# A change to a kernel

A Trainium2 kernel in Tile. Each change is traced through the code before it is run; then its result is given, and at the end why.

## The inputs

From the reference program:

~~~python
D_MODEL = 1024
BATCH = 1
SEQ = 128
DEPTH = 2
DEC_BATCH = 1
DEC_SEQ = 256
PAST_LEN = 128
GRID_W = 64
N_MIXERS = 2
N_S5_LAYERS = (DEPTH + 1) // 2
N_LRU_LAYERS = DEPTH // 2
S5_GROUP = 16
S5_GROUPS = D_MODEL // S5_GROUP
S5_STATE = 64
LRU_WIDTH = D_MODEL
LRU_BLOCKS = 16
LRU_BLOCK = LRU_WIDTH // LRU_BLOCKS
LRU_C = 8.0
CONV_W = 4
CONV_LEFT = 2
D_FF = 2816
ALPHA = (2.0 * DEPTH) ** 0.25
BETA = (8.0 * DEPTH) ** -0.25
LN_EPS = 1e-5
F32 = jnp.float32
kernel_name = "hybrid_s5_rglru_macaron_diffusion_step"
~~~

The reference program's inputs, by name, type and shape:

~~~text
x_prompt: float32 [1, 128, 1024]
x_sample: float32 [1, 256, 1024]
c: float32 [1, 1024]
state_s5: float32 [1, 1, 2, 2, 64, 64]
state_lru: float32 [1, 1, 2, 1024]
c_ctx: float32 [1024]
ada_w: float32 [2, 1024, 9216]
ada_b: float32 [2, 9216]
ln_g: float32 [2, 3, 1024]
ln_b: float32 [2, 3, 1024]
ffn_w_up: float32 [2, 2, 1024, 5632]
ffn_w_down: float32 [2, 2, 2816, 1024]
s5_w_in: float32 [1, 1024, 1024]
s5_a_re: float32 [1, 2, 64, 64]
s5_a_im: float32 [1, 2, 64, 64]
s5_log_dt: float32 [1, 2, 64]
s5_b_re: float32 [1, 64, 64, 16]
s5_b_im: float32 [1, 64, 64, 16]
s5_c_re: float32 [1, 64, 16, 64]
s5_c_im: float32 [1, 64, 16, 64]
s5_d: float32 [1, 1024]
s5_w_glu: float32 [1, 1024, 2048]
lru_w_in: float32 [1, 1024, 2048]
lru_conv_w: float32 [1, 4, 1024]
lru_conv_b: float32 [1, 1024]
lru_w_a: float32 [1, 2, 16, 64, 64]
lru_b_a: float32 [1, 2, 1024]
lru_w_x: float32 [1, 2, 16, 64, 64]
lru_b_x: float32 [1, 2, 1024]
lru_lambda: float32 [1, 2, 1024]
lru_w_out: float32 [1, 1024, 1024]
~~~

## The kernel

This version passes the check below. Parts that the changes do not touch are left out, as marked.

~~~python
from contextlib import ExitStack
import numpy as np
import concourse.bass as bass
from concourse import mybir
F32 = mybir.dt.float32
F32R = mybir.dt.float32r
I32 = mybir.dt.int32
ET = mybir.EngineType
AF = mybir.ActivationFunctionType
OP = mybir.AluOpType
PSUM = bass.MemoryType.PSUM
DRAM = bass.MemoryType.DRAM
D = 1024
NP, NS = 128, 256
N = NP + NS
KT = 8
FT = 22
ALPHA = 4.0 ** 0.25
EPS = 1e-5
Q = 8
NC_ = 49
ADA_BUFS = 3
ADA_VEC = [(0, 2, 2)] + [(1, s, kind) for s in range(3) for kind in range(3) if s < 2 or kind == 2]
# ... lines 24 to 29 stand in the diff
    ps, n = t.ap[0]
    n = n if np_ is None else np_
    return bass.AP(t.tensor, t.offset + p0 * ps + off, [[ps, n]] + [list(d) for d in dims])
def backbone(ctx, tc, a, o):
    nc = tc.nc
    V, S, G, PE = nc.vector, nc.scalar, nc.gpsimd, nc.tensor
    def pool(name, bufs=1, **k):
        return ctx.enter_context(tc.tile_pool(name=name, bufs=bufs, **k))
    def phase(st, name, side="left"):
        return st.enter_context(tc.tile_pool(name=name, bufs=1, side=side, reuse_waits="tile"))
    const = pool("const")
    rawp = pool("raw", 7)
    hip = pool("hi", 5)
    lop = pool("lo", 5)
    adp = pool("ada")
    evp = pool("ev", 2)
    act = pool("act")
    scr = pool("scr", 2)
    sml = pool("sml", 2)
    dram = pool("dram", space=DRAM)
    mmp = pool("mm", 6, space=PSUM)
    aux = pool("aux", 2, space=PSUM)
    def psum():
        return mmp.tile([128, 512], F32, name="mm", tag="mm")
    def psaux():
        return aux.tile([128, 512], F32, name="aux", tag="aux")
# ... lines 56 to 62 stand in the diff
            mod[l, s] = const.tile([128, 3, KT, 2], F32, name=f"mod{l}{s}")
    def ada_chunks():
        for l in range(2):
            for s in range(3):
                groups = [[(0, tp), (1, tp)] for tp in range(4)] if (l, s) == (0, 0) else \
                    [[(kind, tp) for tp in range(4)] for kind in (0, 1)]
                for group in groups + [[(2, tp) for tp in range(4)]]:
                    if (l, s, group[0][0]) in ADA_VEC:
                        vec_todo.extend((l, s, group[0][0], t) for t in range(KT))
                        continue
                    for j in range(len(group)):
                        for kh in range(2):
                            yield l, s, group, j, kh
    vec_todo = []
    ada_todo = list(ada_chunks())
    ada_loaded = []
# ... lines 79 to 83 left out
    def ada_room(pool, bufs):
        assert not any(x[2] for x in ada_loaded)
        ada_extra[:] = pool, bufs, 0
    def ada_load(cap=99, q=nc.gpsimd):
        while ada_todo and len(ada_loaded) < min(cap, ADA_BUFS + ada_extra[1]):
            extra = ada_extra[2] < ada_extra[1]
            pool = ada_extra[0] if extra else adp
            w = pool.tile([128, 4, 256], F32, name="adaw", tag="adaw", bufs=ada_extra[1] if extra else ADA_BUFS)
            ada_extra[2] += extra
            c = ada_todo.pop(0)
            l, s, group, j, kh = c
            kind, tp = group[j]
            q.dma_start(w, a["ada_w"][l, s, kind * 4 + tp, kh])
            ada_loaded.append((c, w, extra))
# ... lines 98 to 103 stand in the diff
            if kh == 0:
                if flush:
                    ada_flush(bank)
                ada_acc[0] = bank()
            acc = ada_acc[0]
            for q in range(4):
                PE.matmul(acc[32 * q:32 * q + 32, :256], cond[:, kh * 4 + q, 6 - 2 * j:38 - 2 * j], w[:, q, :],
                          start=kh == 0, stop=kh == 1, tile_position=(0, 32 * q))
            if load:
                ada_load()
            if kh == 1:
                if j == 0:
                    ada_acc[1] = evp.tile([128, 256], F32, name="adae", tag="adae")
                    S.activation(ada_acc[1], acc[:, :256], AF.Copy)
# ... lines 118 to 121 left out
    def vec_pool():
        st = ExitStack()
        vec[3] = vp = phase(st, "vec")
        vec[:2] = vp.tile([128, 2, D], F32, name="cb"), vp.tile([128, 256], mybir.dt.bfloat16, name="dump")
        nc.sync.dma_start(vec[0], bass.AP(a["condr"].tensor, 0, [[0, 128], [1, 2 * D]]))
        S.activation(vec[0], vec[0], AF.Silu)
        return st
    def ada_vec():
        if not vec_todo:
            return
        l, s, kind, t = vec_todo.pop(0)
# ... lines 133 to 159 left out
    def ada_need(l, s, kinds=(0, 1, 2), tps=range(4)):
        while True:
# ... lines 162 to 166 left out
            elif any((l, s, *x) in need for p in ada_pend for x in p[2] if p[:2] == (l, s)) or not ada_loaded:
                ada_flush()
            else:
                ada_fill(load=ada_extra[0] is None)
                if ada_extra[0] is not None:
                    ada_load(len(ada_loaded) + len(ada_todo) - 64, q=nc.sync)
    def load_const(name):
        t = const.tile(list(a[name].shape), F32, name="c_" + name)
        nc.sync.dma_start(t, a[name])
        return t
    fst = ExitStack()
    ada_room(phase(fst, "ada0"), 6)
# ... lines 179 to 185 stand in the diff
            nc.sync.dma_start(r[:, k, :], a["x"][k])
    load_x(0, 1)
    posr = load_const("posr")
    zero = const.tile([1, 32], F32R, name="zero")
    G.memset(zero.bitcast(F32), 0.0)
    omean = const.tile([128, 1], F32, name="omean")
    G.memset(omean, 1.0 / D)
    hh = act.tile([128, KT, 392], F32R, name="hh")
    hl = act.tile([128, KT, 392], F32R, name="hl")
    lag = const.tile([128, 6, KT], F32, name="lag")
    lab = const.tile([128, 6, KT], F32, name="lab")
    def fetched(src, n):
        raw = rawp.tile([128, 1024], F32, name="raw", tag="raw")
        nc.sync.dma_start(raw[:, :n], src)
        return raw
    def split_raw(raw, n, E=S):
        hi = hip.tile([128, 1024], F32R, name="hi", tag="hi")
        lo = lop.tile([128, 1024], F32R, name="lo", tag="lo")
        if E is S:
            S.activation(hi[:, :n], raw[:, :n], AF.Copy)
        else:
            E.tensor_copy(hi[:, :n], raw[:, :n])
        V.tensor_tensor(lo[:, :n], raw[:, :n], hi[:, :n], op=OP.subtract)
        return hi, lo
    def stream(src, n):
        return split_raw(fetched(src, n), n)
# ... lines 212 to 216 left out
    def load_pairs(srcs):
        return [[stream(src[:, kh * 1024:kh * 1024 + 1024], 1024) for src in srcs] for kh in range(2)]
    def pairs(w, n, xh, xl, at={}):
        ps = [(psum(), psum()) for _ in w[0]]
        for k in range(KT):
            if k in at:
                at[k]()
            for i, t in enumerate(w[k // 4]):
                for ag in range(2):
                    mm3(ps[i][ag][:, :n], t, k % 4 * 256 + ag * 128, xh[:, k, :n], xl[:, k, :n], k == 0, k == KT - 1)
        return ps
    def load_singles(srcs):
        return [stream(src, 1024) for src in srcs]
    def singles(w, n, xh, xl, at={}):
        ps = [psum() for _ in w]
        for k in range(KT):
            if k in at:
                at[k]()
# ... lines 235 to 237 left out
    def params(i, t0=0, t1=KT, out=None):
        m = mod[divmod(i, 3)]
        if out is None:
            out = (sml.tile([128, KT, 2], F32, name="gs", tag="gs"), sml.tile([128, KT, 2], F32, name="bs", tag="bs"))
        gs, bs = out[0][:, t0:t1], out[1][:, t0:t1]
        V.tensor_scalar(gs, m[:, 1, t0:t1], 1.0, None, op0=OP.add)
        if i > 0:
            bc = lambda t: vw(t, (i - 1) * KT + t0, [[1, t1 - t0], [0, 2]])
            V.tensor_tensor(bs, gs, bc(ln_b), op=OP.mult)
            V.tensor_tensor(bs, bs, m[:, 0, t0:t1], op=OP.add)
            V.tensor_tensor(gs, gs, bc(ln_g), op=OP.mult)
# ... lines 249 to 251 left out
    def split_act(src, k, n):
        S.activation(hh[:, k, :n], src, AF.Copy)
        V.tensor_tensor(hl[:, k, :n], src, hh[:, k, :n], op=OP.subtract)
    def modulate(k, gs, bs):
        h = wtile()
        for c0, c1, g in COLS:
            S.activation(h[:, c0:c1], r[:, k, c0:c1], AF.Identity, bias=bs[:, k, g:g + 1], scale=gs[:, k, g:g + 1])
        split_act(h, k, N)
    class Norm:
        def __init__(self, i):
# ... lines 262 to 266 left out
            if i < 5:
                ada_need(*divmod(i + 1, 3), kinds=(0, 1))
                self.gs, self.bs = params(i + 1)
                pp = phase(self.st, f"pre{i}", side="right")
                self.ph = pp.tile([128, KT, NX], F32R, name="ph")
                self.pl = pp.tile([128, KT, NX], F32R, name="pl")
                for j, t in enumerate((self.gs, self.bs)):
                    hi, lo = (x[:, :, N + 2 * j:N + 2 * j + 2] for x in (self.ph, self.pl))
                    S.activation(hi, t, AF.Copy)
                    V.tensor_tensor(lo, t, hi, op=OP.subtract)
        def add(self, m):
            s1, s2 = self.sums
            if m == 0:
                V.tensor_copy(s1, r[:, 0, :])
                S.activation(s2, r[:, 0, :], AF.Square)
            else:
                sq = wtile()
                S.activation(sq, r[:, m, :], AF.Square)
                if self.i == 5 and m == KT - 1:
                    self.last = [(r[:, m, :], sq)]
                    return
                V.tensor_tensor(s1, s1, r[:, m, :], op=OP.add)
                V.tensor_tensor(s2, s2, sq, op=OP.add)
# ... lines 290 to 296 stand in the diff
            w = [load(srcs[j:j + n]) for j in range(0, len(srcs), n)]
            ps = group(w[0], NX, self.ph, self.pl, {4: self.stats})
            for j, x in enumerate(w[1:]):
                ps = ps + group(x, NX, self.ph, self.pl, {} if j else {2: self.spread})
            nxt = load(then)
            self.rest()
            return ps, nxt
        def stats(self):
            st = psaux()
            terms = [self.sums, *self.last]
            PE.matmul(st[:, 0:6], vw(zero, 0, [[0, 128]]), zero[:, 0:6], start=True, stop=False)
            for e, t in enumerate(terms):
# ... lines 309 to 312 left out
            t = lambda n, w=3: sml.tile([128, w], F32, name=n, tag=n)
            mv, t3, nv, yn = t("mv", 6), t("t3"), t("nv"), t("yn", 6)
            y3, nm = yn[:, 0:3], yn[:, 3:6]
            E = V if self.i == 5 else G
            S.activation(mv, st[:, 0:6], AF.Copy)
            E.tensor_tensor(t3, mv[:, 0:3], mv[:, 0:3], op=OP.mult)
            E.tensor_tensor(t3, mv[:, 3:6], t3, op=OP.subtract)
            E.tensor_scalar(t3, t3, 0.0, EPS, op0=OP.max, op1=OP.add)
            E.tensor_scalar(nv, t3, -0.5, None, op0=OP.mult)
            E.tensor_scalar(y3.bitcast(I32), t3.bitcast(I32), -0.5, float(0x5F3759DF), op0=OP.mult, op1=OP.add)
            for _ in range(3):
                E.tensor_tensor(t3, y3, y3, op=OP.mult)
                E.tensor_tensor(t3, t3, nv, op=OP.mult)
                E.tensor_scalar(t3, t3, 1.5, None, op0=OP.add)
                E.tensor_tensor(y3, t3, y3, op=OP.mult)
            E.tensor_scalar(nm, mv[:, 0:3], -1.0, None, op0=OP.mult)
            E.tensor_tensor(nm, nm, y3, op=OP.mult)
            hi, lo = (sml.tile([128, 6], F32R, name=n, tag=n) for n in ("sthi", "stlo"))
            E.tensor_copy(hi, yn)
            E.tensor_tensor(lo, yn, hi, op=OP.subtract)
            self.stat = hi, lo
        def spread(self):
            self.rs = scr.tile([128, N], F32, name="rs", tag="rs", bufs=1)
            self.ms = scr.tile([128, N], F32, name="ms", tag="ms", bufs=1)
            for j, dst in enumerate((self.rs, self.ms)):
# ... lines 338 to 342 left out
                S.activation(dst, ps[:, :N], AF.Copy)
        def rest(self):
            i = self.i
            for k in range(KT):
                V.tensor_tensor(r[:, k, :], r[:, k, :], self.rs, op=OP.mult)
                V.tensor_tensor(r[:, k, :], r[:, k, :], self.ms, op=OP.add)
                modulate(k, self.gs, self.bs)
                G.tensor_scalar(r[:, k, :], r[:, k, :], lag[:, i, k:k + 1], lab[:, i, k:k + 1],
                                op0=OP.mult, op1=OP.add)
        def final(self):
            i = self.i
            on = {k: G if k in (2, 5) else V for k in range(KT)}
            scale = lambda k: on[k].tensor_tensor(r[:, k, :], r[:, k, :], self.rs, op=OP.mult)
            with tc.manual_schedule(engines={ET.DVE, ET.Activation, ET.Pool}):
                scale(0)
                scale(2)
                scale(1)
                for k in (0, 1, 3, 2, 4, 6, 5, 7):
                    if k > 2:
                        scale(k)
                    on[k].tensor_tensor(r[:, k, :], r[:, k, :], self.ms, op=OP.add)
                    S.activation(r[:, k, :], r[:, k, :], AF.Identity, bias=ln_b[:, i, k:k + 1],
                                 scale=ln_g[:, i, k:k + 1])
                    nc.sync.dma_start(o["y"][k], r[:, k, :])
        def apply(self, ps):
            gw = sml.tile([128, 4], F32, name="gw", tag="gw", bufs=4)
# ... lines 369 to 371 left out
            for c0, c1, g in COLS:
                V.scalar_tensor_tensor(t[:, c0:c1], self.ms[:, c0:c1], gw[:, g:g + 1], t[:, c0:c1],
# ... lines 374 to 377 left out
    def ffn(i, splits, prev, side, before_last=None, first=None):
# ... lines 379 to 381 left out
        gate = sml.tile([128, KT, 2], F32, name="gate", tag="gate")
        nf0 = sum(splits[:1])
        zs = []
        def finish(z):
            zh = zp.tile([128, N], F32R, name="zh", tag="zh", bufs=max(splits))
            zl = zp.tile([128, N], F32R, name="zl", tag="zl", bufs=max(splits))
            S.activation(zh, z, AF.Copy)
            V.tensor_tensor(zl, z, zh, op=OP.subtract)
            zs.append((zh, zl))
        def evac(pa, pg):
            sl = scr.tile([128, N], F32, name="sl", tag="sl")
            z = wtile()
            S.activation(sl, pg[:, :N], AF.Silu)
            V.tensor_tensor(z, sl, pa[:, :N], op=OP.mult)
            finish(z)
        def evac_pre(pa, pg):
# ... lines 398 to 400 left out
            for c0, c1, g in COLS:
                S.activation(sl[:, c0:c1], tg[:, c0:c1], AF.Silu, bias=bg[g])
            for c0, c1, g in COLS:
                V.scalar_tensor_tensor(ta[:, c0:c1], ta[:, c0:c1], ba[g], sl[:, c0:c1], op0=OP.add, op1=OP.mult)
            finish(ta)
        with ExitStack() as st:
            f0 = 0
            up = lambda f: a["up"][l, s, f]
            for si, nf in enumerate(splits):
                zs.clear()
                f = f0
                if si == 0:
                    if prev is None:
                        f = 3
                        pss = first(lambda kh: [stream(up(j)[:, kh * 1024:kh * 1024 + 1024], 1024) for j in range(f)])
                        zp = phase(st, f"z{i}")
                        for ps in pss:
                            evac(*ps)
                    else:
                        zp = phase(st, f"z{i}")
                        f = 2
                        pss, w = prev.pre(load_pairs, pairs, [up(j) for j in range(f)], 1, [up(f)])
                        for ps in pss:
                            evac_pre(*ps)
                        prev.close()
# ... lines 426 to 432 stand in the diff
                    G.tensor_scalar(gate, mod[l, s3][:, 2], 0.5, None, op0=OP.mult)
                if si == last:
                    if before_last is not None:
                        before_last()
                    norm = Norm(i)
                for m in range(KT):
                    ps = psum()
                    ws = [stream(a["down"][l, s, m, :, (f0 + k0) * 128:(f0 + min(k0 + 8, nf)) * 128],
                                 (min(k0 + 8, nf) - k0) * 128) for k0 in range(0, nf, 8)]
                    for k in range(nf):
                        if k in (0, 3, 6):
                            side()
                        mm3(ps[:, :N], ws[k // 8], k % 8 * 128, zs[k][0], zs[k][1], k == 0, k == nf - 1)
                    for c0, c1, g in COLS:
                        V.scalar_tensor_tensor(r[:, m, c0:c1], ps[:, c0:c1], gate[:, m, g:g + 1], r[:, m, c0:c1],
                                               op0=OP.mult, op1=OP.add)
                    if si == last:
                        norm.add(m)
                f0 += nf
        return norm
# ... lines 453 to 461 left out
    def vexp(out, x, k, p):
        V.tensor_scalar(x, x, -87.0, 88.0, op0=OP.max, op1=OP.min)
        V.tensor_scalar(k, x, 1.4426950408889634, MAGIC, op0=OP.mult, op1=OP.add)
        V.tensor_scalar(k, k, MAGIC, None, op0=OP.subtract)
# ... lines 466 to 471 left out
        V.tensor_tensor(p, p, x, op=OP.mult)
        V.tensor_tensor(p, p, x, op=OP.mult)
        V.tensor_tensor(p, p, x, op=OP.add)
        V.tensor_scalar(p, p, 1.0, None, op0=OP.add)
        V.tensor_scalar(k, k, MAGIC + 127.0, None, op0=OP.add)
        V.tensor_scalar(k.bitcast(I32), k.bitcast(I32), 23, None, op0=OP.logical_shift_left)
        V.tensor_tensor(out, p, k, op=OP.mult)
    def s5_tables(gp_):
# ... lines 480 to 485 left out
        are, aim, ldt = par[:, 0:64], par[:, 64:128], par[:, 128:192]
        dt, mag, ang, kq, rr, z, sn, cs, t0, t1 = [gp_.tile([128, 64], F32, name=f"s5t{j}") for j in range(10)]
        vexp(dt, ldt, t0, t1)
        V.tensor_tensor(z, dt, are, op=OP.mult)
        vexp(mag, z, t0, t1)
        V.tensor_tensor(ang, dt, aim, op=OP.mult)
        yield
        V.tensor_scalar(t0, ang, 2.0 / np.pi, MAGIC, op0=OP.mult, op1=OP.add)
        V.tensor_scalar(kq, t0, MAGIC, None, op0=OP.subtract)
# ... lines 495 to 497 left out
        V.tensor_tensor(z, rr, rr, op=OP.mult)
        V.tensor_scalar(t0, z, -1.9515295891e-4, 8.3321608736e-3, op0=OP.mult, op1=OP.add)
        V.tensor_tensor(t0, t0, z, op=OP.mult)
        V.scalar_tensor_tensor(t0, t0, -1.6666654611e-1, z, op0=OP.add, op1=OP.mult)
        V.tensor_tensor(t0, t0, rr, op=OP.mult)
        V.tensor_tensor(sn, t0, rr, op=OP.add)
        V.tensor_scalar(t0, z, 2.443315711809948e-5, -1.388731625493765e-3, op0=OP.mult, op1=OP.add)
        V.tensor_tensor(t0, t0, z, op=OP.mult)
        V.scalar_tensor_tensor(t0, t0, 4.166664568298827e-2, z, op0=OP.add, op1=OP.mult)
        V.tensor_tensor(t0, t0, z, op=OP.mult)
        V.scalar_tensor_tensor(t0, z, -0.5, t0, op0=OP.mult, op1=OP.add)
        V.tensor_scalar(cs, t0, 1.0, None, op0=OP.add)
        V.tensor_scalar(t0, kq, 0.25, -0.375, op0=OP.mult, op1=OP.add)
        V.tensor_scalar(t0, t0, MAGIC, None, op0=OP.add)
        V.tensor_scalar(t0, t0, MAGIC, None, op0=OP.subtract)
        V.scalar_tensor_tensor(kq, t0, -4.0, kq, op0=OP.mult, op1=OP.add)
        V.tensor_scalar(t0, kq, 2.0, None, op0=OP.is_equal)
        V.tensor_scalar(t1, kq, 0.0, None, op0=OP.is_equal)
        V.tensor_tensor(t1, t1, t0, op=OP.subtract)
        V.tensor_scalar(t0, kq, 3.0, None, op0=OP.is_equal)
        V.tensor_scalar(ang, kq, 1.0, None, op0=OP.is_equal)
        V.tensor_tensor(ang, ang, t0, op=OP.subtract)
        V.tensor_tensor(rr, sn, t1, op=OP.mult)
        V.tensor_tensor(z, cs, ang, op=OP.mult)
        V.tensor_tensor(rr, rr, z, op=OP.add)
        V.tensor_tensor(z, cs, t1, op=OP.mult)
        V.tensor_tensor(t0, sn, ang, op=OP.mult)
        V.tensor_tensor(z, z, t0, op=OP.subtract)
        pw = gp_.tile([128, 2, 9, 64], F32, name="s5pw", tag="gch", bufs=2)
        G.memset(pw[:, 0, 0, :], 1.0)
        G.memset(pw[:, 1, 0, :], 0.0)
# ... lines 529 to 533 left out
        def cmul(outr, outi, ar, ai, br, bi, dims):
# ... lines 535 to 537 left out
            V.tensor_tensor(outr, p[0], p[1], op=OP.subtract)
# ... lines 539 to 541 left out
        for h in (1, 2, 4):
            P = lambda ri, e: vw(pw, ri * 576 + e * 64, [[64, h], [1, 64]])
            B = lambda ri: vw(pw, ri * 576 + h * 64, [[0, h], [1, 64]])
            cmul(P(0, h + 1), P(1, h + 1), P(0, 1), P(1, 1), B(0), B(1), [[64, h], [1, 64]])
        V.tensor_tensor(t0, are, are, op=OP.mult)
        V.tensor_tensor(t1, aim, aim, op=OP.mult)
        V.tensor_tensor(t0, t0, t1, op=OP.add)
# ... lines 549 to 551 left out
        V.tensor_tensor(t0, mag, are, op=OP.mult)
        V.tensor_tensor(t1, ang, aim, op=OP.mult)
        V.tensor_tensor(t0, t0, t1, op=OP.add)
        V.tensor_tensor(sn, t0, dt, op=OP.mult)
        V.tensor_tensor(t0, ang, are, op=OP.mult)
        V.tensor_tensor(t1, mag, aim, op=OP.mult)
        V.tensor_tensor(t0, t0, t1, op=OP.subtract)
        V.tensor_tensor(cs, t0, dt, op=OP.mult)
# ... lines 560 to 565 left out
        for ri in range(2):
# ... lines 567 to 570 left out
            G.memset(pg[0:64, ri, 9], 0.0)
            G.memset(pg[64:128, ri, 0], 0.0)
        yield
        def build_e(ch):
# ... lines 575 to 580 left out
            G.memset(bb[:, :, 64:80], 0.0)
# ... lines 582 to 584 left out
            cmul(ov(0), ov(1), qv(sn), qv(cs), bv(0), bv(1), [[16, 4], [1, 16]])
            E = gp_.tile([128, 4, 2, 128], F32, name="s5E", tag="ech")
            pv = lambda ri: vw(pe, ri * 512 + g0, [[1, 4], [64, 8], [0, 16]])
            bv = lambda ri: vw(bb, ri * 80, [[16, 4], [0, 8], [1, 16]])
            ov = lambda ri: vw(E, ri * 128, [[256, 4], [16, 8], [1, 16]])
            cmul(ov(0), ov(1), pv(0), pv(1), bv(0), bv(1), [[128, 4], [16, 8], [1, 16]])
            return bc, ncr, bb, E
        def build_g(ch, bc, ncr):
# ... lines 593 to 600 left out
            V.tensor_tensor(ov(0), p[0], p[1], op=OP.subtract)
            p = vw(tq, 0, [[160, 4], [16, 10], [1, 16]])
            G.tensor_tensor(ov(1), cv(ncr, 0), pv(1), op=OP.mult)
            G.tensor_tensor(p, cv(bc, 3), pv(0), op=OP.mult)
            G.tensor_tensor(ov(1), ov(1), p, op=OP.subtract)
            nc.gpsimd.dma_start(gd[ch].rearrange("p (b c) -> p b c", c=128), vw(Gt, 16, [[160, 8], [1, 128]]))
            return Gt
        def store_e(ch, E):
            eo = gp_.tile([128, 1024], F32, name="s5eo", tag="eo")
            for j in range(2):
                pt = psum()
                for b in range(4):
                    PE.transpose(pt[:, b * 128:b * 128 + 128], E[:, j * 2 + b // 2, b % 2, :], ident)
                S.activation(eo[:, j * 512:j * 512 + 512], pt, AF.Copy)
                yield
            nc.gpsimd.dma_start(etd[ch], eo)
        def taps(ch, bb, Gt):
            kx = (psum(), psum())
            for ri in range(2):
                for d in range(2):
                    for q in range(4):
                        PE.matmul(kx[d][32 * q:32 * q + 32, 0:128], bb[64 * d:64 * d + 64, ri, q * 16:q * 16 + 32],
                                  Gt[64 * d:64 * d + 64, q, ri, 32 * d:32 * d + 128],
                                  start=ri == 0, stop=ri == 1, tile_position=(64 * d, 32 * q))
            ks = gp_.tile([128, 240], F32, name="s5ks", tag="ks")
            S.activation(ks[:, 0:128], kx[1][:, 0:128], AF.Copy)
            S.activation(ks[:, 128:240], kx[0][:, 16:128], AF.Copy)
            V.tensor_tensor(ks[:, 112:128], ks[:, 112:128], kx[0][:, 0:16], op=OP.add)
            V.scalar_tensor_tensor(ks[:, 112:128], mask, dsk[:, ch:ch + 1], ks[:, 112:128], op0=OP.mult, op1=OP.add)
            nc.gpsimd.dma_start(kd[ch * 128:ch * 128 + 128], ks)
        cur = build_e(0)
        Gt = build_g(0, *cur[:2])
        for _ in range(5):
            yield
        for ch in range(16):
            yield from store_e(ch, cur[3])
            nxt = build_e(ch + 1) if ch < 15 else None
            yield
            taps(ch, cur[2], Gt)
            yield
            if nxt:
                Gt = build_g(ch + 1, *nxt[:2])
            cur = nxt
            yield
        for s in range(Q):
            nc.gpsimd.dma_start(td[16 * s:16 * s + 16],
                                kd.rearrange("(g j) c -> j g c", j=32)[0:16, :, (7 - s) * 16:(7 - s) * 16 + 128])
        yield
    gen = [None]
    def beside(slots, n, soon=0, nvec=0):
        c = [0, 0]
        n += nvec
        def side():
            c[0] += 1
            if gen[0] is None and c[0] > slots:
                return
            if c[1] < n and (c[0] * n >= (c[1] + 1) * slots or c[1] < soon and c[0] % 2 == 0):
                c[1] += 1
                (ada_vec if c[1] <= nvec else ada_fill)()
            elif gen[0] is not None:
                with tc.high_priority(offset=-120):
                    next(gen[0], None)
        return side
    est = ExitStack()
    early = []
    def s5(i, prev):
        l, s3 = divmod(i, 3)
        with ExitStack() as st:
            sa = phase(st, "s5a")
            Ut = sa.tile([128, 64 * NC_ + 16], F32, name="s5U")
            G.memset(Ut[:, 64 * NC_:], 0.0)
# ... lines 672 to 679 left out
            def proj(h, pre, before_last=None):
                if pre:
                    ps, nxt[0] = prev.pre(load_singles, singles, [sin(j) for j in range(4)], 2, [sin(4), sin(5)])
                else:
                    ps = singles(nxt[0], N, hh, hl) + singles(load_singles([sin(6), sin(7)]), N, hh, hl)
                for m in range(4 * h, 4 * h + 4):
                    j = m % 4
                    stg = stage()
                    G.memset(stg[:, :, 16:17], 0.0)
# ... lines 689 to 695 left out
                    if pre:
                        S.activation(stg[:, :, 17:49], ins, AF.Identity, bias=b[1])
                    else:
                        S.activation(stg[:, :, 17:49], ins, AF.Copy)
# ... lines 700 to 706 left out
            with ExitStack() as st2:
# ... lines 708 to 711 left out
                G.memset(sb[:, 0], 0.0)
                def on_act(o, i):
                    S.activation(o, i, AF.Copy)
                def inputs(b):
                    if b < 4:
                        et = early[b]
                    else:
                        et = rawp.tile([128, 1024], F32, name="raw", tag="raw")
# ... lines 720 to 727 left out
                    src = lambda c0, n, d: vw(px, c0, [[2 * CP, 4], [CP, 2], [1, n]], 64 * d, 64)
# ... lines 729 to 733 left out
                def steps(E, g0, n):
                    for k in range(32):
                        f0, ns = (k, 2) if k < 16 else (17 + k, 1)
                        av = lambda j: vw(a8, j * 128 + g0, [[0, ns], [64, 2], [1, n]])
                        sv = lambda o, d: vw(sb, f0 * 128 + g0 + o, [[17 * 128, ns], [d, 2], [1, n]])
                        new = wtile if E is V else (lambda: sp.tile([128, 4 * n], F32, name="s5p", tag="p", bufs=2))
                        p1, p2 = (vw(new(), 0, [[2 * n, ns], [n, 2], [1, n]]) for _ in range(2))
                        yield E.tensor_tensor(p1, av(0), sv(0, 64), op=OP.mult)
                        yield E.tensor_tensor(p2, av(1), sv(64, -64), op=OP.mult)
                        yield E.tensor_tensor(sv(128, 64), sv(128, 64), p1, op=OP.add)
                        yield E.tensor_tensor(sv(128, 64), sv(128, 64), p2, op=OP.add)
                al = {}
                def al_tiles():
                    for m in range(8):
                        p_, tag = ((hip, "hi"), (lop, "lo"))[m % 2]
                        al[m] = p_.tile([128, 1024], F32R, name="al", tag=tag).bitcast(F32)
                        G.memset(al[m][:, NC_ * 16:], 0.0)
                def align(copy, m, c0, n, s0, dr, d):
                    copy(vw(al[m], c0 * 16, [[16, n], [8, 2], [1, 8]], 64 * d, 64),
                         vw(sb, s0 * 128 + m * 8, [[128 * dr, n], [64, 2], [1, 8]], 64 * d, 64))
                def direct(m):
                    py = psum() if m < 6 else psaux()
                    tt = rawp.tile([128, 1024], F32, name="raw", tag="raw")
# ... lines 757 to 762 left out
                def outputs(m, py):
                    gt = [rawp.tile([128, 1024], F32, name="raw", tag="raw") for _ in range(2)]
                    for j in range(2):
                        nc.sync.dma_start(gt[j], gd[m * 2 + j])
                    for g in range(8):
                        for ri in range(2):
                            c0 = ((g % 4) * 2 + ri) * 128
                            PE.matmul(py[:, g * CP:g * CP + CP], gt[g // 4][:, c0:c0 + 128],
                                      vw(al[m], ri * 8 + g, [[16, CP]]), start=False, stop=g == 7 and ri == 1)
                    Y = sp.tile([128, 8, NC_], F32, name="s5Y", tag="Y", bufs=3)
                    S.activation(Y, vw(py, 0, [[CP, 8], [1, NC_]]), AF.Gelu_apprx_tanh)
# ... lines 774 to 778 left out
                with tc.manual_schedule(engines={ET.Pool}):
                    proj(1, False, al_tiles)
                    with tc.manual_schedule(engines={ET.DVE, ET.Activation, ET.SP}):
# ... lines 782 to 788 left out
                        def split(m, e):
                            if e == 0:
                                S.activation(hh[:, m, :392], yc[m], AF.Copy)
                            else:
                                V.tensor_tensor(hl[:, m, :392], yc[m], hh[:, m, :392], op=OP.subtract)
                        blocks = ((V, 0, 24), (G, 24, 12), (V, 36, 28))
                        for b in range(16):
                            inputs(b)
                            for _, g0, n in blocks:
# ... lines 798 to 803 left out
                        ada_load(6, nc.sync)
                        first, second, third = (steps(*x) for x in blocks)
                        for j in range(128 + 4 * LAG):
                            if j < 128:
                                next(first)
                            if j >= 4 * LAG:
                                next(third)
                        for _ in second:
# ... lines 812 to 832 left out
        ada_load()
        gate = mod[l, s3][:, 2]
        with ExitStack() as st:
            sg_ = phase(st, "s5g")
            norm = None
            def evac(m, pa, pg):
                sg = sg_.tile([128, 392], F32, name="sg", tag="sg", bufs=2)
                S.activation(sg, pg[:, :392], AF.Sigmoid)
                V.tensor_tensor(sg, sg, pa[:, :392], op=OP.mult)
                for c0, cn, k0, g in ((0, 16, 0, 0), (128, 32, 17, 1)):
                    rv = vw(r, m * N + c0, [[Q, cn], [1, Q]])
                    V.scalar_tensor_tensor(rv, vw(sg, k0, [[1, cn], [NC_, Q]]), gate[:, m, g:g + 1], rv,
                                           op0=OP.mult, op1=OP.add)
            side = beside(8 + 4 * 2, 0)
            for m0, n, ks in ((0, 3, range(8)), (3, 1, (0, 2, 4, 6)), (4, 1, (0, 2, 4, 6)), (5, 1, ()), (6, 1, ()), (7, 1, ())):
                w = load_pairs([a["s5glu"][m0 + j] for j in range(n)])
                pss = pairs(w, 392, hh, hl, {k: side for k in ks})
                if m0 == 0:
                    ada_need(l, s3)
                if m0 == 4:
                    norm = Norm(i)
                for j, ps in enumerate(pss):
                    evac(m0 + j, *ps)
                for m in {4: (0, 1, 2), 5: (3, 4), 6: (5, 6), 7: (7,)}.get(m0, ()):
                    norm.add(m)
        return norm
    lrp = {}
    lst = ExitStack()
    def lru_params():
        lp = phase(lst, "lrup", side="right")
# ... lines 863 to 870 left out
        V.tensor_tensor(t[1], lam, t[0], op=OP.min)
        vexp(t[1], t[1], t[2], t[3])
        V.tensor_scalar(t[2], t[1], 2.0, None, op0=OP.add)
        V.reciprocal(t[2], t[2])
        V.tensor_tensor(t[1], t[1], t[2], op=OP.mult)
        V.tensor_tensor(t[2], t[1], t[1], op=OP.mult)
# ... lines 877 to 880 left out
        V.tensor_tensor(t[3], t[3], t[1], op=OP.mult)
        V.tensor_scalar(t[0], t[0], 0.0, None, op0=OP.max)
        V.scalar_tensor_tensor(t[0], t[3], 2.0, t[0], op0=OP.mult, op1=OP.add)
        V.tensor_scalar(s4, t[0], 4.0, None, op0=OP.mult)
        V.tensor_scalar(n8, t[0], -8.0, None, op0=OP.mult)
        lrp.update(par=par, cw=cw, s4=s4, n8=n8)
    def lru(i, prev):
# ... lines 888 to 893 left out
        gt = la.tile([128, KT, N], F32, name="lgt")
# ... lines 895 to 897 left out
        def conv(m, t, b=None):
            if b is not None:
                for c0, c1, g in COLS:
                    S.activation(t[:, c0:c1], t[:, c0:c1], AF.Identity, bias=b[g])
            S.activation(xc[:, m], t[:, :N], AF.Identity, bias=cw[:, 4, m:m + 1], scale=cw[:, 2, m:m + 1])
        def taps(m, t):
            x = xc[:, m]
            for k in (0, 1, 3):
                for c0, c1, _ in COLS:
                    lo, hi = c0 + max(0, 2 - k), c1 - max(0, k - 2)
                    V.scalar_tensor_tensor(x[:, lo:hi], t[:, lo + k - 2:hi + k - 2], cw[:, k, m:m + 1], x[:, lo:hi],
                                           op0=OP.mult, op1=OP.add)
        R, GI, W, LW = {}, {}, {}, {}
        def gate_weights(m):
            LW[m] = rawp.tile([128, 2, 2, 2, 128], F32, name="raw", tag="raw")
            nc.sync.dma_start(LW[m], a["lruw"][m])
        def gates(mm):
            for d in range(2):
                R[mm, d] = lb.tile([128, N], F32, name="lR", tag="lR", bufs=11)
                GI[mm, d] = lb.tile([128, N], F32, name="lG", tag="lG", bufs=11)
                for ax, (dst, bias) in enumerate(((R[mm, d], ba), (GI[mm, d], bx))):
                    ps = psum()
                    PE.matmul(ps[:, :N], LW[mm // 2][:, mm % 2, d, ax, :], xc[:, mm], start=True, stop=True)
                    S.activation(dst, ps[:, :N], AF.Sigmoid, bias=bias[:, d, mm:mm + 1])
            for d in range(2):
                G.tensor_tensor(GI[mm, d], GI[mm, d], xc[:, mm], op=OP.mult)
        def decay(mm):
            for d in range(2):
                W[mm, d] = lb.tile([128, N], F32, name="lW", tag="lW", bufs=5) if d else xc[:, mm]
                A = R[mm, d]
                S.activation(W[mm, d], A, AF.Tanh, scale=s4[:, d, mm:mm + 1])
            for d in range(2):
                A = R[mm, d]
                S.activation(A, A, AF.Exp, scale=n8[:, d, mm:mm + 1])
        def root(mm):
            for d in range(2):
                S.activation(W[mm, d], W[mm, d], AF.Sqrt)
        def scan(mm, E=V):
            w, A, B = ([x[mm, d] for d in range(2)] for x in (W, R, GI))
            for d in range(2):
                V.scalar_tensor_tensor(w[d], A[d], 1.0, w[d], op0=OP.add, op1=OP.mult)
            for d in range(2):
                V.tensor_tensor(B[d], B[d], w[d], op=OP.mult)
            for c0, c1, g in COLS:
                for d in range(2):
                    h = h0[:, d, mm:mm + 1] if g else 0.0
                    q = (lambda x: x[:, c0:c1]) if d == 0 else (lambda x: vw(x, c1 - 1, [[-1, c1 - c0]]))
                    V.tensor_tensor_scan(q(w[d]), q(A[d]), q(B[d]), h, op0=OP.mult, op1=OP.add)
            for d in range(2):
                e = NP - 1 if d == 0 else 0
                G.tensor_copy(fin[:, d, mm:mm + 1], w[d][:, e:e + 1])
            E.tensor_tensor(w[0], w[0], w[1], op=OP.add)
            E.tensor_tensor(gt[:, mm, :], gt[:, mm, :], w[0], op=OP.mult)
        def out_split(mm):
            split_act(gt[:, mm, :], mm, N)
        def gelu(m0, ps):
            for j, p in enumerate(ps):
                S.activation(gt[:, m0 - 8 + j, :], p[:, :N], AF.Gelu_apprx_tanh)
        def two(raws):
            return [split_raw(x, 1024, G) for x in raws]
        ps, w = prev.pre(load_singles, singles, [lin(j) for j in range(4)], 2, [lin(j) for j in range(4, 8)])
        raw = lambda m: fetched(lin(m) if m < 16 else lout(m - 16), 1024)
        prod = lambda w: singles(w, N, hh, hl)
        with tc.manual_schedule(engines={ET.DVE, ET.Activation}):
            ps45 = prod(w[:2])
            gate_weights(0)
            gate_weights(1)
            r8 = [raw(8), raw(9)]
            x = {j: prev.apply(ps[j]) for j in range(2)}
            conv(0, *x[0])
            conv(1, *x[1])
            taps(0, x[0][0])
            x[2] = prev.apply(ps[2])
            taps(1, x[1][0])
            conv(2, *x[2])
            ps67 = prod(w[2:])
            w8 = two(r8)
            r10 = [raw(10)]
# ... lines 976 to 981 left out
            r10.append(raw(11))
# ... lines 983 to 986 left out
            gelu(8, prod(w8))
            for j in range(2):
                conv(6 + j, ps67[j])
            w10 = two(r10)
            gates(0)
            gates(1)
            ada_fill(2)
            for j in range(2):
                taps(6 + j, ps67[j])
            gates(2)
            gates(3)
            r12 = [raw(12), raw(13)]
            p10 = prod(w10)
            w12 = two(r12)
            for mm in range(4):
                decay(mm)
            gate_weights(2)
            gate_weights(3)
            r14 = [raw(14), raw(15)]
            root(0)
            scan(0)
            root(1)
            scan(1)
            root(2)
            root(3)
            p12 = prod(w12)
            gelu(10, p10)
            w14 = two(r14)
            gelu(12, p12)
            scan(2)
            gates(4)
            gates(5)
            ada_fill(2)
            r16 = [raw(j) for j in range(16, 20)]
            gates(6)
            gates(7)
            w16 = two(r16[:1])
            scan(3)
            p14 = prod(w14)
            w16 += two(r16[1:3])
            decay(4)
            out_split(0)
            out_split(1)
            decay(5)
            out_split(2)
            out_split(3)
            decay(6)
            decay(7)
            root(4)
            root(5)
            root(6)
            root(7)
            gelu(14, p14)
            w16 += two(r16[3:])
            scan(4, G)
            scan(5, G)
            out_split(4)
            scan(6, G)
            out_split(5)
            scan(7)
            out_split(6)
            out_split(7)
        nc.sync.dma_start(o["lru"], fin)
        st.close()
        lst.close()
        gate = mod[l, s3][:, 2]
        ada_need(l, s3)
        norm = None
        ws = [w16, load_singles([lout(4)])]
        for m0, n in ((0, 4), (4, 1), (5, 1), (6, 1), (7, 1)):
            psm = singles(ws.pop(0), N, hh, hl, {} if m0 else {k: lambda: ada_fill(2) for k in (4, 5, 6)})
            if m0 + n < 7:
                ws.append(load_singles([lout(m0 + n + 1)]))
            if norm is None:
                norm = Norm(i)
            for j, ps in enumerate(psm):
                m = m0 + j
                for c0, c1, g in COLS:
                    V.scalar_tensor_tensor(r[:, m, c0:c1], ps[:, c0:c1], gate[:, m, g:g + 1], r[:, m, c0:c1],
                                           op0=OP.mult, op1=OP.add)
                norm.add(m)
        return norm
    gst = ExitStack()
    def gen_done():
        for _ in gen[0]:
            pass
        gen[0] = None
        gst.close()
        ep = phase(est, "s5e", side="right")
# ... lines 1076 to 1082 left out
        out[0] = params(0, 2 * tp, 2 * tp + 2, out[0])
        for k in (2 * tp, 2 * tp + 1):
            v = r[:, k, NP:N].rearrange("p (a b) -> p a b", b=64)
            pos = vw(posr, k * 4, [[1, 4], [0, 64]]) if k < 4 else vw(posc[0], (k - 4) * 64, [[0, 4], [1, 64]])
            V.tensor_tensor(v, v, pos, op=OP.add)
            modulate(k, *out[0])
            V.tensor_scalar(r[:, k, :], r[:, k, :], ALPHA, None, op0=OP.mult)
    def first(load):
        w = [load(0), None]
        load_x(2, 3)
        ada_load(8, nc.sync)
        at = {0: lambda: enter(0), 1: lambda: enter(1), 3: lambda: enter(2), 5: lambda: enter(3)}
# ... lines 1095 to 1107 stand in the diff
    identr = const.tile([128, 128], F32R, name="ident")
    ident = identr.bitcast(F32)
    ln_g = const.tile([128, 6, KT], F32, name="c_ln_g")
    ln_b = const.tile([128, 6, KT], F32, name="c_ln_b")
    with tc.manual_schedule(engines={ET.PE}):
        gen[0] = s5_tables(phase(gst, "s5gen", side="right"))
        norm = ffn(0, (8, 7, 7), None, beside(125, 42, 9), gen_done, first)
        V.tensor_scalar(lag, ln_g, ALPHA, None, op0=OP.mult)
# ... lines 1116 to 1123 stand in the diff
        norm.stats()
        norm.spread()
        norm.final()
def _layout(inp):
    f = lambda k: np.asarray(inp[k])
# ... lines 1129 to 1137 stand in the diff
    A["sel"] = sel
    A["ident"] = np.eye(128, dtype=np.float32)
    quarter = D // 4
    omega = (1.0 / (np.float32(10000.0) ** (np.arange(quarter, dtype=np.float32) / np.float32(quarter)))).astype(np.float32)
    emb = lambda n: (lambda g: np.concatenate([np.sin(g), np.cos(g)], -1))(
        np.arange(n, dtype=np.float32)[:, None] * omega[None, :])
    A["posr"] = emb(NS // 64).T.reshape(4, 128, NS // 64).transpose(1, 0, 2)
    A["posc"] = emb(64).T.reshape(4, 128, 64).transpose(1, 0, 2)
# ... lines 1146 to 1152 stand in the diff
    A["up"] = f("ffn_w_up").reshape(2, 2, KT, 128, 2, FT, 128).transpose(0, 1, 5, 3, 2, 4, 6).reshape(2, 2, FT, 128, 2048)
    A["down"] = f("ffn_w_down").reshape(2, 2, FT, 128, KT, 128).transpose(0, 1, 4, 3, 2, 5).reshape(2, 2, KT, 128, FT * 128)
    two = lambda w, n: w.reshape(KT, 128, n, 2, 128).transpose(2, 1, 3, 0, 4).reshape(n, 128, 2048)
    A["s5in"] = two(f("s5_w_in")[0].reshape(D, KT, 8, 16).swapaxes(2, 3), 4)
    A["s5glu"] = f("s5_w_glu")[0].reshape(KT, 8, 16, 2 * D).swapaxes(1, 2).reshape(KT, 128, 2, KT, 128).transpose(3, 1, 0, 2, 4).reshape(KT, 128, 2048)
    A["lruin"] = two(f("lru_w_in")[0], 8)
    A["lruout"] = two(f("lru_w_out")[0], 4)
    gp = lambda v: v.transpose(0, 2, 1).reshape(128, 64)
    ldt = np.broadcast_to(f("s5_log_dt")[0][:, :, None], (2, 64, 64))
    A["s5a"] = np.concatenate([gp(f("s5_a_re")[0]), gp(f("s5_a_im")[0]), gp(ldt)], 1)
    gb = lambda v: np.concatenate([v.transpose(1, 0, 2).reshape(64, 16, 4, 16)] * 2, 0)
    ct = lambda v: gb(v.transpose(0, 2, 1))
    A["s5bc"] = np.stack([gb(f("s5_b_re")[0]), gb(f("s5_b_im")[0]), ct(f("s5_c_re")[0]), ct(f("s5_c_im")[0])],
                         0).transpose(2, 1, 0, 3, 4).reshape(16, 128, 4, 64)
    dsk = np.zeros((4, 32, 16), np.float32)
    dsk[:, :16] = f("s5_d")[0].reshape(16, 4, 16).transpose(1, 2, 0)
    A["s5d"] = dsk.reshape(128, 16)
    mask = np.zeros((4, 32, 16), np.float32)
    mask[:, :16] = np.eye(16, dtype=np.float32)
    A["s5mask"] = mask.reshape(128, 16)
    A["s5s0"] = f("state_s5")[0, 0].transpose(0, 3, 1, 2).reshape(128, 2, 64)
    ch = lambda v: v.reshape(-1, KT, 128).transpose(2, 0, 1)
    A["lrupar"] = np.stack([ch(f("lru_lambda")[0]), ch(f("lru_b_a")[0]), ch(f("lru_b_x")[0]), ch(f("state_lru")[0, 0]),
                            ], 1)
    A["lruconv"] = np.concatenate([ch(f("lru_conv_w")[0]), ch(f("lru_conv_b")[0])], 1)
    w = np.zeros((KT, 2, 2, 128, 128), np.float32)
    for ax, k in enumerate(("lru_w_a", "lru_w_x")):
        v = f(k)[0].reshape(2, KT, 2, 64, 64)
        for b in range(2):
            w[:, :, ax, 64 * b:64 * b + 64, 64 * b:64 * b + 64] = v[:, :, b].transpose(1, 0, 2, 3)
    A["lruw"] = w.reshape(4, 2, 2, 2, 128, 128).transpose(0, 4, 1, 2, 3, 5)
    return {k: np.ascontiguousarray(v, dtype=np.float32) for k, v in A.items()}
_OUTS = {"y": (KT, 128, N), "s5": (128, 2, 64), "lru": (128, 2, KT)}
def kernel(**inputs):
# ... lines 1187 to 1197 left out
    y = res["out_y"].reshape(D, N).T
    yp = np.ascontiguousarray(y[:NP])[None]
    ys = np.ascontiguousarray(y[NP:])[None]
    s5 = res["out_s5"].reshape(2, 64, 2, 64).transpose(0, 2, 3, 1)[None, None]
    lru = res["out_lru"].transpose(1, 2, 0).reshape(1, 1, 2, D)
    return yp, ys, np.ascontiguousarray(s5), np.ascontiguousarray(lru)
~~~

## The check

Each version is built for the chip and then run in the instruction-level simulator with its race detector on. The run must end, and the outputs must be finite and agree with the reference within bounds. A version can fail by a data race, a semaphore race, a deadlock, NaN or inf, wrong values, a read of memory that it has not written, or a refusal by the build. The simulator fills memory that was never written with NaN and refuses most reads of bytes that still belong to an earlier tile. Tile gives a tile its slot at its first write; tiles of one tag take their slots in the order in which the code first writes them, while other ready work may be reordered; a deadlock over slots is found when the kernel is built.

## Change 1, to the kernel above

~~~diff
--- before.py
+++ after.py
@@ -24,6 +24,7 @@
 NX = N + 4
 CP = 64
 LAG = 22
+SK = 0
 ADAS = 4, 2
 COLS = ((0, NP, 0), (NP, N, 1))
 def vw(t, off, dims, p0=0, np_=None):
@@ -56,7 +57,9 @@
     def wtile():
         return scr.tile([128, N], F32, name="w", tag="w", bufs=4)
     cond = const.tile([128, KT, 38], F32, name="cond")
-    nc.sync.dma_start(cond, a["cond"])
+    G.memset(cond, 0.0)
+    cs = sml.tile([128, KT, 2], F32, name="cs", tag="gs")
+    nc.sync.dma_start(cs, a["cond"])
     mod = {}
     for l in range(2):
         for s in range(3):
@@ -98,6 +101,7 @@
     def ada_fill(n=1, load=True, bank=psaux, flush=True):
         for _ in range(n):
             if not ada_loaded:
+                ada_load()
                 return
             (l, s, group, j, kh), w, extra = ada_loaded.pop(0)
             ada_extra[2] -= extra
@@ -179,7 +183,7 @@
     ada_load(4, nc.sync)
     sel = load_const("sel")
     ada_b = load_const("ada_b")
-    S.activation(cond, cond, AF.Silu)
+    S.activation(cond[:, :, 6:8], cs, AF.Silu)
     r = act.tile([128, KT, N], F32, name="r")
     def load_x(*ks):
         for k in ks:
@@ -290,7 +294,7 @@
             if self.i < 5:
                 w = wtile()
                 for c0, c1, g in COLS:
-                    V.tensor_scalar(w[:, c0:c1], r[:, m, c0:c1], self.gs[:, m, g:g + 1], None, op0=OP.mult)
+                    S.activation(w[:, c0:c1], r[:, m, c0:c1], AF.Copy, scale=self.gs[:, m, g:g + 1])
                 S.activation(self.ph[:, m, :N], w, AF.Copy)
                 V.tensor_tensor(self.pl[:, m, :N], w, self.ph[:, m, :N], op=OP.subtract)
         def pre(self, load, group, srcs, n, then):
@@ -426,7 +430,7 @@
                         evac(*pairs(w, N, hh, hl)[0])
                         f += 1
                 while f < f0 + nf:
-                    evac(*pairs(load_pairs([up(f)]), N, hh, hl, {k: side for k in (0, 2, 4, 6)})[0])
+                    evac(*pairs(load_pairs([up(f)]), N, hh, hl, {k: side for k in (0, 2, 4, 6)[:SK if i and f + 1 == f0 + nf else 4]})[0])
                     f += 1
                 if si == 0:
                     ada_need(l, s3)
@@ -1095,13 +1099,12 @@
         load_x(4, 5, 6, 7)
         posc.append(load_const("posc"))
         w[1] = load(1)
+        ps = pairs(w, N, hh, hl, at)
         eye = scr.tile([128, N], F32, name="eye", tag="rs", bufs=1)[:, :128]
         for t, n in ((eye, "ident"), (ln_g, "ln_g"), (ln_b, "ln_b")):
             nc.sync.dma_start(t, a[n])
         G.tensor_copy(identr, eye)
-        ps = pairs(w, N, hh, hl, at)
         ada_room(None, 0)
-        ada_load()
         fst.close()
         return ps
     posc = []
@@ -1116,8 +1119,8 @@
         V.tensor_scalar(lab, ln_b, ALPHA, None, op0=OP.mult)
         norm = s5(1, norm)
         with vec_pool():
-            norm = ffn(2, (11, 11), norm, beside(124, 0, 0, 28))
-            norm = ffn(3, (11, 11), norm, beside(124, 6, 0, len(vec_todo) - KT), lru_params)
+            norm = ffn(2, (11, 11), norm, beside(116 + 2 * SK, 0, 0, 28))
+            norm = ffn(3, (11, 11), norm, beside(116 + 2 * SK, 6, 0, len(vec_todo) - KT), lru_params)
         norm = lru(4, norm)
         with vec_pool():
             norm = ffn(5, (11, 11), norm, beside(30, 0, 0, KT))
@@ -1129,9 +1132,9 @@
     A = {}
     x = np.concatenate([f("x_prompt")[0], f("x_sample")[0]], 0)
     A["x"] = x.T.reshape(KT, 128, N)
-    cond = np.zeros((38, D), np.float32)
-    cond[6], cond[7] = f("c_ctx"), f("c")[0]
-    A["cond"] = cond.reshape(38, KT, 128).transpose(2, 1, 0)
+    c2 = np.stack([f("c_ctx"), f("c")[0]])
+    A["cond"] = c2.reshape(2, KT, 128).transpose(2, 1, 0)
+    A["condr"] = c2.reshape(1, 2 * D)
     sel = np.zeros((128, 8), np.float32)
     for j in range(8):
         sel[j::32, j] = 1.0
@@ -1146,7 +1149,6 @@
     A["ada_b"] = f("ada_b").reshape(6, 24, 128).transpose(2, 0, 1)
     A["ln_g"] = f("ln_g").reshape(6, KT, 128).transpose(2, 0, 1)
     A["ln_b"] = f("ln_b").reshape(6, KT, 128).transpose(2, 0, 1)
-    A["condr"] = np.stack([f("c_ctx"), f("c")[0]]).reshape(1, 2 * D)
     A["ada_t"] = np.stack([f("ada_w")[l, :, (s * 3 + kind) * D:(s * 3 + kind + 1) * D].T.reshape(KT, 128, 1024)
                            for l, s, kind in ADA_VEC])
     A["ada_w"] = f("ada_w").reshape(2, 2, 4, 128, 3, 12, 256).transpose(0, 4, 5, 1, 3, 2, 6)
~~~

### Trace

1. The hunks, in order.
 - `SK = 0` is a new constant.
 - `cond` gets `G.memset(cond, 0.0)`. A tile `cs` [128, 8, 2] in `sml`, tag "gs", takes the DMA of `a["cond"]`.
 - `ada_fill` calls `ada_load()` before returning when nothing is loaded.
 - Silu reads `cs` and writes `cond[:, :, 6:8]`.
 - `Norm` scales by an ACT Copy with a pointer scale, where it used a VectorE multiply.
 - The last up tile of each split loses its side calls when `i` is non-zero.
 - In `first`, `pairs` moves before the `eye`, `ln_g`, `ln_b` DMAs, and one `ada_load()` goes.
 - `beside` slots go from 124 to 116 for ffn 2 and 3.
 - The host layout gives `cond` two rows; `condr` moves to the same array.

2. Shapes of the condition. `c2` is (2, 1024); `reshape(2, KT, 128).transpose(2, 1, 0)` gives (128, 8, 2), the shape of `cs`. The stack is the expression the old `condr` line used, so its operands stack. Formerly rows 6 and 7 held data, the rest zero, and Silu(0) is 0. Now the memset gives the zeros and Silu fills columns 6 and 7. The matmul takes `cond[:, kh * 4 + q, 6 - 2 * j:38 - 2 * j]`: 6:38 for j=0, 0:32 for j=3. All 38 columns are written, with the same values.

3. Could memset, Silu and the matmuls be unordered? They run on Pool, ACT and PE and touch the same tile, so Tile records write-after-write and read-after-write and emits the semaphores. `cs` is written by its DMA before Silu reads it. Memset and Silu are legal on those engines in SBUF fp32.

4. Does the tag "gs" run out of its two slots? `cs` is last read by the early Silu. Next on the tag is the tile of `params(0, ...)`, made in `enter`, then the one from `Norm(0)`. The third first write waits only on `cs`, whose reader needs nothing later. No cycle arises, and the size equals that of `gs`.

5. Moved lines in `first`. Does anything in `pairs(..., at)` read `identr`, `ln_g` or `ln_b` before they are written? `enter` calls `params(0, ...)`, and the ln reads stand under `if i > 0`. The printed use of `ident` is `store_e`, reached through `side`, which runs after `first` returns. The body of `ada_flush` is left out; the loaded `sel` and `ada_b` are plainly its constants, but no printed line proves it avoids `ident`. `Norm(0)` reads `ln_b` far later. `eye` holds the one "rs" slot until the Pool copy, and `spread` takes it afterwards.

6. The removed `ada_load()`. `ADA_VEC` has 1 + 3 + 3 + 1 = 8 entries, so 10 of 18 kinds are chunked: 10 × 8 = 80 chunks. `first` consumes the 16 of (0,0) kinds 0 and 1, because the reload cap is loaded + todo − 64, which ends at 0. `ada_loaded` is then empty with 64 in `ada_todo`, and the assert in `ada_room` holds. Previously three loads followed there.

7. Can `ada_need` now spin, since `not ada_loaded` leads only to `ada_flush()`? The next call is ffn 0 at `si == 0`, after f = 3..7 with four sides each, 20 calls. With `beside(125, 42, 9)`, call 2 meets `c[1] < soon`, enters `ada_fill`, finds nothing, and loads 3 chunks into `adp` (extra is 0 < 0, false). Calls 4, 6, ..., 18 make 8 fills, each reloading. Kind 2 of (0,0) has 4 × 2 = 8 chunks, all accumulated and awaiting at most a flush. The spin is excluded.

8. Later chunk totals. ffn 0 now does 41 fills, not 42. `ada_need` for (0,1) and (0,2) kinds 0 and 1 requires 8 + 24 + 16 = 48 and fills the difference. The last 16 are met by 6 in ffn 3, 4 in `lru`, and 3 × 2 at the output matmuls. `ada_need` in `Norm(4)` would take any remainder. An empty-list call with no todo loads nothing.

9. Side counts. The slice parses as `[:(SK if i and f + 1 == f0 + nf else 4)]`; ffn 0 keeps four. For ffn 2 the first split starts its while loop at f = 3: 28 calls up, 24 down, then 40 and 24, total 116, equal to the new slots. The old total was 32 + 24 + 44 + 24 = 124.

10. Is the gate's vector work finished by the first `ada_need`? In ffn 2, 28 calls give floor(28 × 28 / 116) = 6 of the 8 for (0,2,2). Formerly floor(32 × 28 / 124) = 7, also short, and the version that passes reads that gate right after. So the omitted part of `ada_need` must drain `vec_todo`; otherwise the old gate would have read unwritten `mod`. Two pops take the place of one.

11. The same in ffn 5: `beside(30, 0, 0, KT)` used to finish 8 by call 30 of 32. Now 28 calls give floor(224 / 30) = 7, and the eighth is drained by that path while `vec_pool` is open. A later surplus `ada_vec` returns on an empty list.

12. Does any vector work fall outside `vec_pool`? ffn 2 pops 28 + 2 = 30 of 64. `len(vec_todo) - KT` is then 26, n = 32, and the 116 calls finish all 32. That is 56 pops, which ends with (1,1,2), the last one `lru` needs. `Norm(3)` is made after 92 calls: floor(92 × 32 / 116) = 25 pops, 55 in all, above the 48 that (1,1) kinds 0 and 1 need.

13. ACT Copy with a scale. The Trainium skill's ScalarE page states `out = func(scale * in + bias)` with scale as an immediate or a per-partition pointer. `self.gs[:, m, g:g + 1]` is [128, 1] fp32 in SBUF and the bias stays immediate. The product matches the old one, and `w` is wholly written by the two `COLS` pieces. The second ACT Copy and the VectorE subtract read `w` under Tile's tracking. "w" keeps 4 slots, and `add` holds at most `sq` and `w`, so no circular wait appears.

14. Weighing. No certain fault appears. The riskiest new state is the empty `ada_loaded` after `first`; it is closed by the new `ada_load()` in `ada_fill`, reached at side call 2 ahead of `ada_need`. Next is the 7-of-8 count in ffn 5, covered by the drain that the old 7-of-8 in ffn 2 already required. Residual doubt sits in the unseen `ada_flush` and in the builder's handling of Copy with a pointer scale. The version is expected to pass.

Verdict before the run: it passes the check (chance of passing: 87 in 100).

### Result

The version deadlocked.

~~~text
DeadlockException: Deadlock detected!
Tile adaw_5908 (needed by I-5909, InstDMACopy from kernel.py::99) is waiting for a slot of tag 'adaw' (without tag= or offset=, a tile's tag is its name) of pool 'ada' (bufs=3); all of that tag's slots are held by adaw_3705, adaw_3813, adaw_3947.
Tile aux_5029 (needed by I-5032, InstMatmult from kernel.py::762) is waiting for a slot of tag 'aux' (without tag= or offset=, a tile's tag is its name) of pool 'aux' (bufs=2); all of that tag's slots are held by aux_3942, aux_5017.
Tile raw_5739 (needed by I-5741, InstDMACopy from kernel.py::770) is waiting for a slot of tag 'raw' (without tag= or offset=, a tile's tag is its name) of pool 'raw' (bufs=7); all of that tag's slots are held by raw_5030, raw_5633, raw_5634, raw_5662, raw_5663, raw_5689, raw_5690.
If the tiles on a line above must be live at the same time, raise bufs= for their tag or give some of them another tag.
  line 1196, in kernel: with _tile.TileContext(nc) as tc:
~~~

## Trying a fix

Tag "aux" has two slots. aux_3942 and aux_5017 hold them, and aux_5029 waits at line 762, likely in `direct(7)`, with aux_5017 from `direct(6)`. aux_3942 is likely an open `ada_acc[0]`. In ffn 0, side call 2 only loads, because the change removed `ada_load()` from `first`, yet it counts as one of 42. Hence 41 fills: the 41st, at call 125, is a `kh == 0` half, and its `kh == 1` partner must come later on PE, whose order is manual. That also explains adaw_5908 and raw_5739 stuck behind it. The repair needs an even number of real fills before `s5`: 43 firings, one being the load. `soon` goes to 10, so nine fills precede the first `ada_need`, as before. Restoring the early load would undo the change.

~~~diff
--- before.py
+++ after.py
@@ -1115,5 +1115,5 @@
     with tc.manual_schedule(engines={ET.PE}):
         gen[0] = s5_tables(phase(gst, "s5gen", side="right"))
-        norm = ffn(0, (8, 7, 7), None, beside(125, 42, 9), gen_done, first)
+        norm = ffn(0, (8, 7, 7), None, beside(125, 43, 10), gen_done, first)
         V.tensor_scalar(lag, ln_g, ALPHA, None, op0=OP.mult)
         V.tensor_scalar(lab, ln_b, ALPHA, None, op0=OP.mult)
~~~

By call 124 there are floor(124 × 43 / 125) = 42 firings and thus 41 fills, as in the passing kernel when `Norm(0)` is made; call 125 gives fill 42 and closes the pair, so both "aux" slots are free for `direct`. One generator step moves into the drain of `gen_done`, which takes whatever remains. No space is added. A second fault hidden behind the deadlock, such as the short vector count in ffn 5, is the main doubt. Chance of passing: 86 in 100.

The patched version passed the check.

The run confirms that 43 firings, one of them only a load, end the deadlock; the patched version was not run on a chip. It does not test `soon` at 10 alone. The patch cures the fault and gives up no hunk. "Restoring the early load would undo the change" is false: it takes back one line. "The first `ada_need`" is ffn 0's `ada_need(l, s3)`; `first` likely reaches an earlier one. Filling after the load in `ada_fill` is another place, which no run here tried. The matmul of line 762 stands in left-out lines of `direct`. The numbers in the message fit the reading of aux_3942 as `ada_acc[0]`: between it and adaw_3947 there is room for exactly the four matmuls that `ada_fill` issues before its next load.

## Why change 1 failed

A slot is held until the last access of its tile, and `manual_schedule(engines={ET.PE})` keeps TensorE in code order. So a half-done sum must be closed in the code before matmuls that need every slot of its tag. The rule comes from the code and the message. `side` in `s5` has `n` = 0, so no fill from it closes the pair, and the `ada_need` calls in the last loop of `s5` stand in the code after `direct`. Before the change, the `ada_load()` in `first` made every counted fill of ffn 0 consume a chunk.

On a chip. The build stops while the instructions are being ordered, so no program exists and nothing reaches a chip.

The trace in hindsight. Step 8 stopped short, although its counts hold. It recorded "ffn 0 now does 41 fills, not 42" and then checked only that the totals came out, treating one late chunk as harmless. It did not ask what a fill leaves held, although `start=kh == 0, stop=kh == 1` makes fills come in pairs.

Step 7 is true, but it shows only that `ada_need` cannot spin, and says nothing of the bank that an odd count leaves open. The false conclusion is in step 14, which named the empty `ada_loaded` as the riskiest state and took it as closed by the new `ada_load()` in `ada_fill`. That line still lets one counted call consume no chunk. The patched version keeps the line and adds one firing to make up for it.

To carry over. When a change alters how many calls advance a PSUM sum that takes several calls, and the engine keeps code order, check whether a sum is still open at each later point that needs every slot of that tag at once, and not only whether the total is eventually reached. For a sum of two calls, as here, that is a check of parity.
